# A change to a kernel

A Trainium2 kernel in raw Bass. Each change is traced through the code before it is run; then its result is given, and at the end why.

## The inputs

From the reference program:

~~~python
D_MODEL = 1024
BATCH = 1
SEQ = 512
DEPTH = 2
N_A = max(1, DEPTH // 2)
N_B = DEPTH - N_A
HGRN_HEADS = 8
HGRN_DK = D_MODEL // HGRN_HEADS
HGRN_DV = D_MODEL // HGRN_HEADS
HGRN_FDIM = HGRN_HEADS * HGRN_DK
HGRN_CHUNK = 16
SB_HEADS = 8
SB_HEAD_DIM = 128
SB_DIM = SB_HEADS * SB_HEAD_DIM
SB_QBLOCK = 128
PEER_HEADS = 4
PEER_NKEYS = 128
PEER_N = PEER_NKEYS * PEER_NKEYS
PEER_DK = 256
PEER_TOPK = 16
PEER_TOKEN_BLOCK = 128
NORM_EPS = 1e-6
DEPTH_2 = 1
H_A = 4
DK_A = 128
DV_A = 128
W_A = H_A * DV_A
CONV_W = 4
CHUNK = 64
H_B = 4
R_KV = 128
DV_B = 128
W_B = H_B * DV_B
H_IDX = 8
D_IDX = 64
TOPK_MAX = 256
Q_BLOCK = 128
N_BUCKETS = 32
MAX_EXACT = 16
MAX_DIST = 128
EPS = 1e-6
SPLITS = (3 * W_A, W_A, H_A, H_A, H_B * R_KV, R_KV, W_B, H_IDX * D_IDX, D_IDX, H_IDX)
SPLIT_OFFSETS = (3072 // 2, 2048, 2052, 2056, 2568, 2696, 3208, 3720, 3784)
D_IN = 3792
_drawn_inputs = setup_inputs
def setup_inputs(seed=0):
    out = dict(first_inputs(seed))
    for name, value in second_inputs(seed + 1).items():
        if name != "x":
            out[name + "_2"] = value
    return out
def setup_inputs(seed=0):
    import zlib
    import numpy as np
    out = dict(_drawn_inputs(seed))
    spreads = {}
    factors = {'norm_mix_g': 5.547,
     'norm_ffn_g': 11.333,
     'hgrn_lb_logits': 3.596,
     'hgrn_onorm_g': 7.281,
     'kv_ada_b': 5.399,
     'kv_norm_g': 7.911,
     'final_norm_g': 2.695,
     'b_ada_2': 4.402,
     'g_gdn_2': 27.914,
     'g_kv_2': 8.0,
     'rel_bias_2': 2.828,
     'g_post_2': 10.834}
    for name, (base, spread) in spreads.items():
        noise = np.random.default_rng([zlib.crc32(name.encode()), seed]).standard_normal(out[name].shape)
        drawn = base * np.exp(spread * noise) if base else spread * noise
        out[name] = __import__('jax').numpy.asarray(drawn.astype(out[name].dtype))
    for name, factor in factors.items():
        out[name] = (out[name] * factor).astype(out[name].dtype)
    return out
~~~

## The kernel

This version passes the check below. Parts that the changes do not touch are left out, as marked.

~~~python
from contextlib import ExitStack
import concourse.bass as bass
from concourse import mybir
P = 128
T = 512
NT = T // P
D = 1024
ND = D // P
H = 8
CH = 16
NCH = P // CH
EPS = 1e-6
PH = 4
TOPK = 16
NKEYS = 128
NEXP = NKEYS * NKEYS
SLOTS = PH * TOPK
HA = 4
HB = 4
# ... lines 20 to 26 left out
WCOLS = 512
NRING = 3
VCOLS = 512
VK = 2
NVRING = 5
NPART = 2
# ... lines 33 to 38 stand in the diff
F32 = mybir.dt.float32
I32 = mybir.dt.int32
# ... lines 41 to 51 left out
MOD0, MOD1, MODK, MOD2, NMOD = 0, 48, 96, 112, 136
C_ID, C_ONE, C_GE, C_LE = 0, 1, 2, 3
NCONST = 4
class Chain:
    def __init__(self, eng, sem):
        self.eng, self.sem, self.n = eng, sem, 0
    def __call__(self, ins, but=0):
        self.n += 1
        ins.then_inc(self.sem, 1)
        if self.n > but:
            self.eng.wait_ge(self.sem, self.n - but)
def slab_plan():
# ... lines 64 to 75 stand in the diff
def vector_plan():
    wide = [("ada_w", 0, 6), ("ada_w", 1, 6), ("kv_ada_w", None, 2), ("w_ada_2", 0, 3)]
    return [(name, layer, c, k) for name, layer, n in wide for c in range(0, n * D, VCOLS) for k in range(0, ND, VK)]
# ... lines 79 to 81 left out
def build(nc, io, out, ctx):
    uses = {}
    def sbuf(stack, name, shape, dt=F32):
        uses[name] = uses.get(name, 0) + 1
        if uses[name] > 1:
            name = f"{name}_{uses[name]}"
        return stack.enter_context(nc.sbuf_tensor(name, shape, dt))
    spent = []
    def sems(stack, *names):
        some = [nc.alloc_semaphore(name=n) for n in names]
        stack.callback(spent.extend, some)
        return some
# ... lines 94 to 97 left out
    ps = ctx.enter_context(nc.psum_tensor("ps", [P, 8, 512], F32))
# ... lines 99 to 101 left out
    mod = sbuf(ctx, "mod", [P, NMOD])
    lb = sbuf(ctx, "lb", [P, 2, H])
    h = sbuf(ctx, "h", [P, NT, D])
    xT = sbuf(ctx, "xT", [P, ND, T])
    rows = sbuf(ctx, "rows", [P, 4, D])
    ring = sbuf(ctx, "ring", [P, NRING, ND, WCOLS])
    ident, ones = const[:, C_ID, :], const[:, C_ONE, :]
    suffix, prefix = const[:, C_GE, :], const[:, C_LE, :]
    below, upto, causal = imask[:, 0, :], imask[:, 1, :], imask[:, 2, :]
    def v(name, i=0, n=None):
        a, m = VEC[name]
        return vec[:, a + i:a + i + (m if n is None else n)]
    plan = slab_plan()
    kept_of, first_of = [], {}
# ... lines 116 to 128 stand in the diff
        return ring[:, i % NRING]
# ... lines 130 to 136 stand in the diff
    v_loaded = sems(ctx, *[f"v_loaded{i}" for i in range(NVRING)])
    def load_vslab(eng, i):
        if i < len(vslabs):
            eng.dma_start(vring[:, i % NVRING].rearrange("p k n -> p (k n)"), io["vslabs"][i]).then_inc(v_loaded[i % NVRING], 16)
    def project(name, slab_jobs, vectors=(), after=None, beside=None, banks=range(6)):
        jobs = [(i, job) for i, js in slab_jobs for job in js]
# ... lines 143 to 155 left out
                def _(sp):
                    for i, _ in slab_jobs:
                        n = last_job[i]
                        sp.wait_ge(filled, n + 1)
                        sp.wait_ge(taken[jobs[n][1][1]], order[jobs[n][1][1]].index(n) + 1)
                        load_slab(sp, i + NRING)
                    if nv and not jobs:
                        sp.wait_ge(part_sum, VK * (nv - 4))
                        for i in range(NRING):
                            load_slab(sp, i)
                @block.gpsimd
                def _(pool):
                    for m in range(nv):
                        pool.wait_ge(part_sum, VK * (m + 1))
                        load_vslab(pool, v0 + m + NVRING)
# ... lines 171 to 200 left out
                def _(act):
                    step = Chain(act, act_step)
                    for n, (i, (mms, eng, evac)) in enumerate(jobs):
                        if eng == "act":
                            act.wait_ge(filled, n + 1)
                            evac(nc.scalar, ps[:, banks[n % NBANK], :], step).then_inc(act_out, 1)
                        if beside:
                            beside["act"](act, n)
# ... lines 209 to 262 left out
    def func_out(dst, func, scale=1.0):
# ... lines 264 to 266 left out
    def norm_to_xT(name, mods, work=None):
# ... lines 268 to 309 left out
                def _(pe):
                    for k in range(ND):
                        for t in range(NT):
                            if k == 0:
                                pe.wait_ge(scaled, t + 1)
                            mm = nc.tensor.transpose(ps[:, k, P * t:P * t + P], xn[:, t, P * k:P * k + P], ident)
                        mm.then_inc(turned, 1)
    def root(act, n, x, root_in, root_mid, root_out):
        act.wait_ge(root_in, n + 1)
        nc.scalar.activation(x, x, ACT.Ln).then_inc(root_mid, 1)
        act.wait_ge(root_mid, n + 1)
        nc.scalar.activation(x, x, ACT.Exp, scale=-0.5).then_inc(root_out, 1)
    LOG, CUM, EXPS, PREP, REACH = range(5)
    TURN, OUT, SUM, ROOT, GATE = range(REACH + NCH + 1, REACH + NCH + 6)
# ... lines 324 to 329 left out
    def hgrn_half(st, p, tl, q_all, f_all, v_all, g_all):
# ... lines 331 to 340 left out
        ss = sbuf(st, f"hg{p}_ss", [P, H])
# ... lines 342 to 418 left out
        def dve_side(dve):
# ... lines 420 to 430 left out
            for s in range(HSTEPS):
                for u, k in hgrn_at.get(s, []):
# ... lines 433 to 493 left out
                    elif k == SUM:
                        dve.wait_ge(o_out, 2 * u + 2)
                        step(ve.tensor_reduce(ss[:], f_of[t], AX.X, ALU.add))
                        ve.tensor_scalar(ss[:], ss[:], 1.0 / P, EPS, ALU.mult, ALU.add).then_inc(root_in, 1)
                    elif k == GATE:
                        dve.wait_ge(root_out, u + 1)
                        step(ve.tensor_tensor(q_of[t], q_of[t], ss[:].unsqueeze(2).broadcast_to([P, H, P]), ALU.mult))
                        if t < NT - 1:
                            dve.wait_ge(st_done, u + 1)
# ... lines 503 to 509 stand in the diff
            if not made:
                made.append(side(eng))
            if n >= lag:
                next(made[0], None)
            if n == 31:
                for _ in made[0]:
                    pass
# ... lines 517 to 613 stand in the diff
        asks = [(0, -4, -2)] if p else [(0, -7, -5), (1, -4, -2)]
        stages = {"product": 0, "take": 2, "soft": 2, "top": 4, "sums": 4, "total": 7, "expo": 8, "output": 9, "return": 11}
        at = {"mean": 2, "root": 2, "scale": 3}
        jobs, s = [], 4
# ... lines 618 to 633 left out
        steps = s + 2 * H + 3
# ... lines 635 to 652 left out
        plan = side_plan(p)
# ... lines 654 to 670 left out
    def mix_side(st, p, z, sp_, mask, qr, other_read, finished, bank_free):
        k_all, vs_all = ring[:, 1], ring[:, 2].rearrange("p k n -> p (k n)").rearrange("p (t d) -> p t d", t=NT)
        c0 = 2 * P * p
        own = slice(c0, c0 + 2 * P)
        q_in = xT[:, :, 2 * P - c0:4 * P - c0]
        wide = lambda x: x.rearrange("p (a b) -> p a b", b=2 * P)
        xn = lambda t: q_in[:, 4 * t:4 * t + 4, :]
        width = [2 * P if n <= 2 * p else P for n in range(2 * p + 2)]
        total = sum(width)
# ... lines 680 to 686 stand in the diff
         added, ask_out, made, z_out, small, logs, sp_ready, cs_done, z_sum, weights, o_done, o_out, dve_s) = sems(
# ... lines 688 to 960 left out
    def second_side(st, p, half, whole, frow, frow_loaded, other_read=None, finished=None):
        c0 = 2 * P * p
        own = slice(c0, c0 + 2 * P)
# ... lines 964 to 970 stand in the diff
        (squared, root_in, root_mid, root_out, normed, scaled, turned, turn_act, turn_dve, job_done, act_out, dve_out, dve_s) = sems(
# ... lines 972 to 974 left out
        gain, scale, shift = v("pre_g"), mod[:, MOD2 + 8:MOD2 + 16], mod[:, MOD2:MOD2 + 8]
# ... lines 976 to 1045 left out
        def dve_side(dve):
            step = Chain(dve, dve_s)
            ve = nc.vector
            for s in range(SECOND_STEPS):
# ... lines 1050 to 1068 left out
                for n in second_evac_at.get(s, []):
# ... lines 1070 to 1077 left out
                    elif kind in ON_DVE:
# ... lines 1079 to 1087 left out
                        else:
# ... lines 1089 to 1097 left out
                            ins = ve.scalar_tensor_tensor(half["qkv"][:, i, :], raw[:, 3:3 + 2 * P], cw[:, 3, i:i + 1], tap[:, 0, :],
                                                          ALU.mult, ALU.add)
# ... lines 1100 to 1110 stand in the diff
            hot = sbuf(st, "hot", [P, SLOTS, TOPK])
            cand = hot[:].rearrange("p (h k) i -> p h (k i)", h=PH)
# ... lines 1113 to 1129 left out
            landed = sems(st, *[f"landed{i}" for i in range(GRING)])
            (keys_loaded, made, made_out, scored, taken, routed, dotted, gelu_done, diag_ready, used_pe, sum_out, best_ready,
             exps, shared, dve_s, iota_ready, moved, eye_ready, gated, finished, frow_loaded) = sems(st, *["peer_" + x for x in (
                "keys", "made", "made_out", "scored", "taken", "routed", "dotted", "gelu", "diag", "used_pe", "sum_out", "best",
                "exps", "shared", "dve", "iota", "moved", "eye", "gated", "finished", "frow")])
            table = io["peer_uv"].rearrange("l n d -> (l n) d")
# ... lines 1136 to 1141 stand in the diff
            for w in range(NW):
                if w < NT:
# ... lines 1144 to 1146 left out
            def made_by(w):
                return number["back", w, 1] + 1
            make_at, take_at, score_at = {}, {}, {}
            for w in range(1, NW):
# ... lines 1151 to 1155 left out
                elif w in COLD:
                    at = SLOTS * (w - 1) + SIDE_END
                for m in range(2):
# ... lines 1159 to 1165 stand in the diff
                if half:
# ... lines 1167 to 1179 stand in the diff
                    while done[p] < until:
                        next(programs[p])
# ... lines 1182 to 1270 left out
            with nc.Block() as block:
# ... lines 1272 to 1290 stand in the diff
                            pe.wait_ge(sides[(w - NT) // 2]["ask_out"], H)
# ... lines 1292 to 1296 left out
                    def make(kind, w, m, half):
                        j = number[kind, w, m]
                        bank = 2 + j % 2
                        if half == 0 or kind == "back":
                            if j >= 2:
                                pe.wait_ge(made_out, j - 1)
                            if kind == "back" or w:
# ... lines 1304 to 1309 stand in the diff
                            for k in range(ND):
                                mm = nc.tensor.matmul(ps[:, bank, P * half:P * half + P], slab(Q0_SLABS[g])[:, k, c:c + P],
# ... lines 1312 to 1354 left out
                def _(act):
# ... lines 1356 to 1371 left out
                    def move(w):
                        act.wait_ge(used_pe, SLOTS * (w + 1))
                        for i in range(2):
                            here = slice(HALF * i, HALF * i + HALF)
                            for g in range(2):
                                there = slice(HALF * (i ^ g), HALF * (i ^ g) + HALF)
                                nc.scalar.activation(xk[here, w % 2, 512 * g:512 * g + 512], ps[there, i, :], ACT.Copy).then_inc(moved, 1)
                    for m in range(NQ):
                        take("query", 0, m)
                    for m in range(2):
# ... lines 1382 to 1388 stand in the diff
                            act.wait_ge(shared, shared_by(w, k // TOPK))
                        act.wait_ge(dotted, n + 1)
                        nc.scalar.activation(gelu_of[:, n % 2, :], eye2[:], ACT.Gelu, scale=hid[:, w % 2, k:k + 1]).then_inc(gelu_done, 1)
# ... lines 1392 to 1404 left out
                def _(dve):
                    step = Chain(dve, dve_s)
# ... lines 1407 to 1412 stand in the diff
                        dve.wait_ge(finished, w + 1)
                    nc.vector.tensor_tensor(eye2[:], ident[:, 0:HALF], ident[:, HALF:P], ALU.add).then_inc(eye_ready, 1)
                    pieces = route(0, step)
# ... lines 1416 to 1422 stand in the diff
                            dve.wait_ge(made_out, made_by(w))
                        row_in = got[:, n % GRING, 0, :]
# ... lines 1425 to 1450 left out
    def second_half(halves, whole, gp_row, gain_b, ckvT, score, bias, bias_loaded):
        with ExitStack() as st:
# ... lines 1453 to 1462 left out
            (row_loaded, loaded, wide_ready, brow_done, brow_out, brow_stored, gp_ready, diag_ready, summed, gp_out, squared, normed,
             ckv_turned, dve_s, root_in, root_mid, root_out, frow_seen) = sems(
                st, *["sh_" + x for x in (
# ... lines 1466 to 1472 stand in the diff
            pieces = search(st, halves, whole["ik"], whole["iw"], score, 24, (side["act_out"], 5))
# ... lines 1474 to 1476 left out
            with nc.Block(no_gpsimd_drain=True) as block:
                @block.sync
                def _(sp):
                    sp.sem_inc(frow_seen, 16)
                    sp.dma_start(gain_b[:, 0:136], io["rowvec"][0:1, D:D + 136].broadcast_to([P, 136])).then_inc(row_loaded, 16)
                    for i in range(NSMALL, NSECOND):
                        sp.wait_ge(side["job_done"], i - NSMALL + 1)
                        load_small(sp, q0 + i)
                @block.gpsimd
                def _(pool):
                    pool.dma_start(hot[:], io["by_bucket"]).then_inc(loaded, 16)
                    pool.dma_start(rbias[:], io["rel_bias"]).then_inc(loaded, 16)
                    pool.wait_ge(brow_out, 2 * HB)
                    pool.dma_start(scratch, brow[:]).then_inc(brow_stored, 16)
                    pool.wait_ge(brow_stored, 16)
                    pool.dma_start(bias[:], bass.AP(scratch.tensor, P - 1, [[HB * ZR - 1, P], [ZR, HB], [1, T]])).then_inc(bias_loaded, 16)
# ... lines 1493 to 1571 left out
        pair_made, rel_out, rel_used, best8, dve_s = sems(st, "pair_made", "rel_out", "rel_used", "best8", "search_dve")
# ... lines 1573 to 1634 left out
    def sparse(halves, ckv, ckvT, score, bias, bias_loaded):
        with ExitStack() as st:
# ... lines 1637 to 1647 left out
            LOGIT, PEAK, EXP, SHARE, TURN, SUM, VALUE = range(7)
# ... lines 1649 to 1652 left out
                def _(sp):
                    sp.dma_start(w_uv[:], io["w_uv_2"][0].rearrange("h r d -> r h d")).then_inc(loaded, 16)
                    sp.wait_ge(loaded, 16)
# ... lines 1656 to 1733 left out
    def delta(halves, ba, gain_b, gp_row):
        with ExitStack() as st:
# ... lines 1736 to 1747 left out
                def _(sp):
                    sp.dma_start(levels[:], io["levels"]).then_inc(levels_loaded, 16)
                    for g in range(2):
                        sp.dma_start(w_out[:, g].rearrange("p k n -> p (k n)"), io["slabs"][first_of["out2"] + g]).then_inc(w_out_loaded, 16)
# ... lines 1752 to 1773 left out
                def _(act):
                    nc.scalar.activation(beta[:], ba[:, :, 0:4], ACT.Exp, scale=-1.0).then_inc(pre_act, 1)
                    nc.scalar.activation(egc[:, 0, :], gain_b[:, 128:132], ACT.Exp).then_inc(pre_act, 1)
                    act.wait_ge(pre_ready, 2)
                    nc.scalar.activation(gt[:], gt[:], ACT.Exp, scale=-1.0).then_inc(pre_act, 1)
                    act.wait_ge(pre_act, 3)
                    nc.scalar.activation(gt[:], gt[:], ACT.Ln, bias=1.0).then_inc(pre_act, 1)
                    act.wait_ge(pre_ready, 4)
                    nc.scalar.activation(egc[:], gc[:], ACT.Exp)
                @block.tensor
                def _(pe):
                    pe.wait_ge(pre_ready, 3)
                    nc.tensor.matmul(ps[:, 0, 0:NG], prefix, g[:].rearrange("p t h -> p (t h)"), start=True,
                                     stop=True).then_inc(gc_done, 1)
# ... lines 1788 to 1810 left out
            RAW, ROW, SQUARE, EXPS, NORM, TOKEN, TURN, LA, EYE = range(9)
# ... lines 1812 to 1816 left out
            MIX = LAST + 1
# ... lines 1818 to 1889 left out
                                mm = nc.tensor.matmul(bank(t, 0)[:, a, :], tl["at"][:, a, :], tl["vn"][:, a, :], start=(t == 0),
                                                      stop=True)
# ... lines 1892 to 1956 left out
                def _(sp):
                    for t in range(NT):
                        sp.wait_ge(sigs[t % 2]["ready"], t // 2 + 1)
                        sp.dma_start(out[0, P * t:P * t + P, :], h[:, t, :]).then_inc(stored, 16)
                    sp.wait_ge(stored, 16 * NT)
# ... lines 1962 to 1975 left out
                            step(ve.tensor_tensor(tl["xn"], bank(t, 3), col3(gc[:, t, :]), ALU.subtract))
# ... lines 1977 to 1982 left out
                            ve.tensor_reduce(tl["ss"][:, 0, :], tl["lt"], AX.X, ALU.add)
                            step(ve.tensor_reduce(tl["ss"][:, 1, :], tl["at"], AX.X, ALU.add))
                            ve.tensor_scalar(tl["ss"], tl["ss"], EPS, None, ALU.add).then_inc(sg["root_in"], 1)
# ... lines 1986 to 2005 left out
                            ve.tensor_tensor(tl["at"], bank(t, 0), tl["decay"], ALU.mult)
# ... lines 2007 to 2009 left out
                            ve.tensor_tensor(tl["xn"], eye, bank(t, 1), ALU.subtract).then_inc(sg["x"], 1)
# ... lines 2011 to 2020 left out
                                ve.tensor_tensor(tl["xn"], tl["xn"], bank(t, 2), ALU.subtract)
# ... lines 2022 to 2034 left out
                            ve.tensor_scalar(ss[:, 0, :], ss[:, 0, :], 1.0 / P, EPS, ALU.mult, ALU.add).then_inc(sg["root_in"], 1)
# ... lines 2036 to 2047 left out
                            ve.tensor_scalar(one, one, 1.0 / D, EPS, ALU.mult, ALU.add).then_inc(sg["root_in"], 1)
# ... lines 2049 to 2056 left out
                            ve.tensor_tensor(h[:, t, 512:1024], h[:, t, 512:1024], parts[1], ALU.add).then_inc(sg["ready"], 1)
# ... lines 2058 to 2065 left out
                def _(sp):
                    sp.dma_start(vec[:], io["vec"]).then_inc(loaded, 16)
                    sp.dma_start(const[:], io["const"]).then_inc(loaded, 16)
                    sp.dma_start(imask[:], io["imask"]).then_inc(loaded, 16)
                    sp.dma_start(h[:], io["x"][0].rearrange("(t p) d -> p t d", p=P)).then_inc(h_loaded, 16)
                    sp.wait_ge(loaded, 48)
                    sp.wait_ge(h_loaded, 16)
                @block.gpsimd
                def _(pool):
                    for i in range(NVRING):
                        load_vslab(pool, i)
                @block.scalar
                def _(act):
                    act.wait_ge(loaded, 48)
                    nc.scalar.activation(e[:, 0, :], v("c", 0, 16), ACT.Exp, scale=-1.0).then_inc(powers, 1)
                    act.wait_ge(shifted, 1)
                    nc.scalar.activation(e[:, 1, :], e[:, 1, :], ACT.Exp).then_inc(powers, 1)
# ... lines 2083 to 2099 left out
    with ExitStack() as st:
        q_all = sbuf(st, "q_all", [P, H, T])
        f_all = sbuf(st, "f_all", [P, H, T])
        v_all = sbuf(st, "v_all", [P, NT, D])
# ... lines 2104 to 2110 left out
                    step(nc.vector.tensor_tensor(mod[:, a:b], ps[:, 7, a:b], v("bias", a, b - a), ALU.add))
# ... lines 2112 to 2147 left out
        with ExitStack() as st_b:
            tl = dict(own_tiles, logf=quarter(xT, 2), cum=quarter(xT, 3), qd0=quarter(q_all, 0), kd0=quarter(q_all, 1),
                      ke0=quarter(f_all, 0), qd1=quarter(f_all, 1), kd1=flat_tile(g_all[:, 0, :]), ke1=flat_tile(g_all[:, 1, :]))
# ... lines 2151 to 2190 stand in the diff
    whole = {"ik": kept[:, 0:T], "ckv": kept[:, 512:1024].rearrange("p (t x) -> p t x", t=NT),
             "ba": kept[:, 1024:1056].rearrange("p (t x) -> p t x", t=NT),
# ... lines 2193 to 2198 left out
    half_a = {"qkv": four(slot1[:, 0:3072]), "z_a": four(slot1[:, 3072:4096]), "z_b": four(slot2[:, 0:1024]),
              "q_b": four(slot2[:, 1024:2048]), "iq": four(slot2[:, 2048:3072]), "raw": slot2[:, 3072:3331],
              "tap": four(slot2[:, 3331:3843])}
    with ExitStack() as st:
# ... lines 2203 to 2209 stand in the diff
    import numpy as np
# ... lines 2211 to 2213 left out
    def cols(x, n):
# ... lines 2215 to 2259 left out
~~~

## The check

Each version is built for the chip and then run in the instruction-level simulator with its race detector on. The run must end, and the outputs must be finite and agree with the reference within bounds. A version can fail by a data race, a semaphore race, a deadlock, NaN or inf, wrong values, a read of memory that it has not written, or a refusal by the build. The simulator fills memory that was never written with NaN and refuses most reads of bytes that still belong to an earlier tile. The race detector takes semaphore waits and drains, with what follows from them, as order. Queue order serves between TensorE's matmuls and transposes, except in the row-tile case below; on another engine it does not order a compute instruction's write after an earlier compute instruction's read, whatever the distance. It also counts as data races, when nothing orders them, two engines on one PSUM bank and 32-partition quadrant, reads included; two matmuls from different row tiles of one tiling mode into one bank and quadrant; and two Pool instructions in which different Q7 cores both read or both write the same 16 partitions, the cores being counted from each operand's start partition. A wait on an engine's compute instruction covers its earlier compute instructions. Most reads of SBUF or PSUM bytes last written under another tensor's name are refused, padding included.

## Change 1, to the kernel above

~~~diff
--- before.py
+++ after.py
@@ -33,6 +33,8 @@
 NSMALL = 4
 SMALLS = 40
 NSECOND = 31
+MIX_Q = 2 * ND
+SECOND_Q = MIX_Q + 2 * SMALLS
 GRING = 8
 NDIAG = 4
 HALF = P // 2
@@ -64,12 +66,13 @@
     def cut(name, layer, n):
         return [(name, layer, [(WCOLS * i, WCOLS)]) for i in range(n)]
     plan = {"hgrn_in": cut("hgrn_w_in", 0, 8),
-            "hgrn_out": cut("hgrn_w_out", 0, 2), "peer_q0": cut("peer_w_q", 0, 2),
+            "peer_q0": cut("peer_w_q", 0, 2),
             "out2": cut("w_out_2", 0, 2)}
     return plan
 def small_plan():
     wide = [("kv_w", None, 2), ("sb_w_q", 0, 1), ("sb_w_out", 0, 1), ("peer_w_q", 1, 1)]
-    some = [(name, layer, [(c, P)]) for name, layer, n in wide for c in range(0, n * D, P)]
+    some = [("hgrn_w_out", 0, [(c, P)]) for c in range(0, D, P)]
+    some += [(name, layer, [(c, P)]) for name, layer, n in wide for c in range(0, n * D, P)]
     second = [[(2048, 8), (3784, 8)], [(2568, P)], [(3720, 64), (3720, 64)]]
     second += [[(c + P * i, P)] for c, n in ((3208, 4), (0, 12), (1536, 4), (2056, 4), (2696, 4)) for i in range(n)]
     return some + [("w_in_2", 0, pieces) for pieces in second]
@@ -116,13 +119,13 @@
     for key, some in plan.items():
         first_of[key] = len(kept_of)
         kept_of += some
-    in0, out0, q0 = (list(range(first_of[key], first_of[key] + len(plan[key]))) for key in ("hgrn_in", "hgrn_out", "peer_q0"))
-    slabs = in0 + in0 + [q0[0], out0[0], out0[1], None, q0[1]]
-    OUT_SLABS, Q0_SLABS = (17, 18), (16, 20)
+    in0, q0 = (list(range(first_of[key], first_of[key] + len(plan[key]))) for key in ("hgrn_in", "peer_q0"))
+    slabs = in0 + in0 + q0
+    Q0_SLABS = (16, 17)
     w_loaded = sems(ctx, *[f"w_loaded{i}" for i in range(NRING)])
     w_parts = [16 * (i // NRING + 1) for i in range(len(slabs))]
     def load_slab(eng, i):
-        if i >= len(slabs) or slabs[i] is None:
+        if i >= len(slabs):
             return
         eng.dma_start(ring[:, i % NRING].rearrange("p k n -> p (k n)"), io["slabs"][slabs[i]]).then_inc(w_loaded[i % NRING], 16)
     def slab(i):
@@ -130,7 +133,12 @@
     s_loaded = sems(ctx, *[f"s_loaded{i}" for i in range(NSMALL)])
     sring = ring[:, 0].rearrange("p k n -> p (k n)").rearrange("p (b k n) -> p b k n", b=NSMALL, k=ND)
     def load_small(eng, q):
-        i = q % SMALLS if q < 2 * SMALLS else SMALLS + (q - 2 * SMALLS) % NSECOND
+        if q < MIX_Q:
+            i = q % ND
+        elif q < SECOND_Q:
+            i = ND + (q - MIX_Q) % SMALLS
+        else:
+            i = ND + SMALLS + (q - SECOND_Q) % NSECOND
         eng.dma_start(sring[:, q % NSMALL].rearrange("p k n -> p (k n)"), io["small"][i]).then_inc(
             s_loaded[q % NSMALL], 16)
     vslabs = vector_plan()
@@ -503,7 +511,7 @@
                         ve.tensor_tensor(head(v_all[:, t, :]), q_of[t], head(g_all[:, t, :]), ALU.mult).then_inc(gated, 1)
                         dve.wait_ge(gated, u + 1)
                 yield
-        return {"pe": pe_side, "act": act_side, "dve": dve_side}
+        return {"pe": pe_side, "act": act_side, "dve": dve_side, "gated": gated}
     def paced(side, lag):
         made = []
         def beside(eng, n):
@@ -517,97 +525,160 @@
         return beside
     def beside_hgrn(mine, fill):
         for s, _ in enumerate(mine):
-            if s >= 2 and s % 2 == 0:
+            if s:
                 next(fill, None)
         for _ in fill:
             pass
-    BACK_TURN, BACK_JOB, BACK_STEPS = 3, 5, 16
-    def back_half(st, p, v_all, made_rows, h_ready):
+    def front_half(st, p, spread, tmp, xn, ss, norm_a, first_rows, last_rows, h_ready=None, turn=None):
         own = slice(2 * P * p, 2 * P * p + 2 * P)
-        gain = v("onorm_g")
-        spread = sbuf(st, f"hb{p}_spread", [P, ND, P])
-        tmp = sbuf(st, f"hb{p}_tmp", [P, WCOLS])
-        diag_ready, summed, row_out, turned, turn_act, turn_dve, job_done, added, dve_s = sems(
-            st, *[f"hb{p}_{x}" for x in ("diag_ready", "summed", "row_out", "turned", "turn_act", "turn_dve", "job_done", "added", "dve")])
         cols = [mod[:, MOD0 + 16:MOD0 + 24], mod[:, MOD0 + 40:MOD0 + 48],
                 mod[:, MOD1 + 16:MOD1 + 24], mod[:, MOD1 + 40:MOD1 + 48]]
-        jobs = [(g, t) for g in range(2) for t in range(2)]
+        gain, scale, shift = v("ffn_g", 0, 8), mod[:, MOD0 + 32:MOD0 + 40], mod[:, MOD0 + 24:MOD0 + 32]
+        made = first_rows + last_rows
+        (diag_ready, summed, row_out, job_done, added, squared, root_in, root_mid, root_out, scaled, turned, turn_act, turn_dve,
+         dve_s) = sems(st, *[f"fr{p}_{x}" for x in (
+             "diag_ready", "summed", "row_out", "job_done", "added", "squared", "root_in", "root_mid", "root_out", "scaled", "turned",
+             "turn_act", "turn_dve", "dve")])
+        row_at = {3 * i: i for i in range(len(first_rows))}
+        s = 3 * len(first_rows) if turn is None else 5
+        JOB = s
+        NORM = JOB + 2 * ND + 4
+        STEPS = NORM + 8
+        row_at |= {STEPS + 3 * i: len(first_rows) + i for i in range(len(last_rows))}
+        STEPS += 3 * len(last_rows)
         def pe_side(pe):
-            for s in range(BACK_STEPS):
-                if s == 1:
-                    for n, i in enumerate(made_rows):
-                        pe.wait_ge(diag_ready, n + 1)
-                        if n:
-                            pe.wait_ge(row_out, n)
-                        for g in range(2):
-                            mm = nc.tensor.matmul(ps[:, 4 + g, :], ones, spread[:, 4 * g:4 * g + 4, :], start=True, stop=True)
-                        mm.then_inc(summed, 1)
-                if s == BACK_TURN:
-                    pe.wait_ge(row_out, len(made_rows))
-                    for k in range(ND):
-                        for t in range(2):
-                            c = 2 * P * (k % 2) + P * t
-                            mm = nc.tensor.transpose(ps[:, 4 + k // 2, c:c + P], v_all[:, 2 * p + t, P * k:P * k + P], ident)
-                        if k % 2:
-                            mm.then_inc(turned, 1)
-                if s >= BACK_JOB and s < BACK_JOB + 2 * len(jobs):
-                    n, part = divmod(s - BACK_JOB, 2)
-                    g, t = jobs[n]
-                    if n == 0 and part == 0:
+            for s in range(STEPS):
+                if s - 1 in row_at:
+                    n = row_at[s - 1]
+                    pe.wait_ge(diag_ready, n + 1)
+                    if n:
+                        pe.wait_ge(row_out, n)
+                    if n == len(first_rows):
                         pe.wait_ge(turn_act, 4)
                         pe.wait_ge(turn_dve, 4)
-                    if t == 0 and part == 0:
-                        i = OUT_SLABS[g]
-                        pe.wait_ge(w_loaded[i % NRING], w_parts[i])
-                    c0 = 2 * P * p + P * t
-                    for k in range(4 * part, 4 * part + 4):
-                        mm = nc.tensor.matmul(ps[:, 4 + n, :], xT[:, k, c0:c0 + P], slab(OUT_SLABS[g])[:, k, :],
+                    for g in range(2):
+                        mm = nc.tensor.matmul(ps[:, 4 + g, :], ones, spread[:, 4 * g:4 * g + 4, :], start=True, stop=True)
+                    mm.then_inc(summed, 1)
+                if s == 3 and turn is not None:
+                    pe.wait_ge(row_out, len(first_rows))
+                    turn["pe"](pe)
+                if JOB <= s < JOB + 2 * ND:
+                    n, part = divmod(s - JOB, 2)
+                    if part == 0:
+                        if n == 0:
+                            pe.wait_ge(row_out, len(first_rows))
+                            if turn is not None:
+                                pe.wait_ge(turn["act_out"], 4)
+                                pe.wait_ge(turn["dve_out"], 4)
+                        if n >= 4:
+                            pe.wait_ge(added, n - 3)
+                        q = ND * p + n
+                        pe.wait_ge(s_loaded[q % NSMALL], 16 * (q // NSMALL + 1))
+                    w = sring[:, (ND * p + n) % NSMALL]
+                    c0 = 2 * P * p + P * part
+                    for k in range(ND):
+                        mm = nc.tensor.matmul(ps[:, 4 + n % 4, P * part:P * part + P], xT[:, k, c0:c0 + P], w[:, k, :],
                                               start=(k == 0), stop=(k == ND - 1))
                     if part:
                         mm.then_inc(job_done, 1)
+                if s in (NORM + 4, NORM + 5):
+                    pe.wait_ge(scaled, 2)
+                    for j in range(2 * (s - NORM - 4), 2 * (s - NORM - 4) + 2):
+                        for k in range(2):
+                            for t in range(2):
+                                mm = nc.tensor.transpose(ps[:, 4 + j, P * (2 * k + t):P * (2 * k + t) + P],
+                                                         xn[:, t, P * (2 * j + k):P * (2 * j + k) + P], ident)
+                        mm.then_inc(turned, 1)
                 yield
         def act_side(act):
-            for s in range(BACK_STEPS):
-                if s == 2:
-                    for n, i in enumerate(made_rows):
-                        act.wait_ge(summed, n + 1)
-                        nc.scalar.activation(rows[:, i, :], ps[:, 4:6, :].rearrange("p a b -> p (a b)"), ACT.Copy).then_inc(row_out, 1)
-                if s == BACK_TURN + 1:
-                    for k in range(4):
-                        act.wait_ge(turned, k // 2 + 1)
-                        nc.scalar.activation(xT[:, k, own], ps[:, 4 + k // 2, 2 * P * (k % 2):2 * P * (k % 2) + 2 * P], ACT.Copy,
-                                             scale=gain[:, k:k + 1]).then_inc(turn_act, 1)
+            for s in range(STEPS):
+                if s - 2 in row_at:
+                    n = row_at[s - 2]
+                    act.wait_ge(summed, n + 1)
+                    nc.scalar.activation(rows[:, made[n], :], ps[:, 4:6, :].rearrange("p a b -> p (a b)"), ACT.Copy).then_inc(row_out, 1)
+                if s == 4 and turn is not None:
+                    turn["act"](act)
+                if s == NORM:
+                    act.wait_ge(added, ND)
+                    for t in range(2):
+                        ins = nc.scalar.activation(xn[:, t, :], h[:, 2 * p + t, :], ACT.Square, accum_out=ss[:, t:t + 1])
+                    ins.then_inc(squared, 1)
+                if s == NORM + 2:
+                    nc.scalar.preload_act_table_set("natural_log_exp_and_others")
+                    root(act, 0, ss, root_in, root_mid, root_out)
+                if s in (NORM + 6, NORM + 7):
+                    for j in range(2 * (s - NORM - 6), 2 * (s - NORM - 6) + 2):
+                        act.wait_ge(turn_dve, j + 1)
+                        nc.scalar.activation(xT[:, 2 * j, own], ps[:, 4 + j, 0:2 * P], ACT.Identity, bias=shift[:, 2 * j:2 * j + 1],
+                                             scale=norm_a[:, 2 * j:2 * j + 1]).then_inc(turn_act, 1)
                 yield
         def dve_side(dve):
             step = Chain(dve, dve_s)
             ve = nc.vector
-            for s in range(BACK_STEPS):
-                if s == 1:
-                    for n, i in enumerate(made_rows):
-                        if n:
-                            dve.wait_ge(summed, n)
-                        ve.tensor_tensor(spread[:], ident.unsqueeze(1).broadcast_to([P, ND, P]),
-                                         cols[i].unsqueeze(2).broadcast_to([P, ND, P]), ALU.mult).then_inc(diag_ready, 1)
-                if s == BACK_TURN + 1:
-                    for k in range(4, ND):
-                        dve.wait_ge(turned, k // 2 + 1)
-                        ve.tensor_scalar(xT[:, k, own], ps[:, 4 + k // 2, 2 * P * (k % 2):2 * P * (k % 2) + 2 * P], gain[:, k:k + 1],
-                                         None, ALU.mult).then_inc(turn_dve, 1)
-                if s >= BACK_JOB + 3 and (s - BACK_JOB - 3) % 2 == 0 and (s - BACK_JOB - 3) // 2 < len(jobs):
-                    n = (s - BACK_JOB - 3) // 2
-                    g, t = jobs[n]
-                    here = h[:, 2 * p + t, WCOLS * g:WCOLS * g + WCOLS]
+            for s in range(STEPS):
+                if s in row_at:
+                    n = row_at[s]
+                    if n:
+                        dve.wait_ge(summed, n)
+                    ve.tensor_tensor(spread, ident.unsqueeze(1).broadcast_to([P, ND, P]),
+                                     cols[made[n]].unsqueeze(2).broadcast_to([P, ND, P]), ALU.mult).then_inc(diag_ready, 1)
+                if s == 4 and turn is not None:
+                    turn["dve"](dve)
+                if s >= JOB + 3 and (s - JOB - 3) % 2 == 0 and (s - JOB - 3) // 2 < ND:
+                    n = (s - JOB - 3) // 2
+                    here = h[:, 2 * p:2 * p + 2, P * n:P * n + P]
                     dve.wait_ge(job_done, n + 1)
                     if n == 0 and h_ready is not None:
                         dve.wait_ge(h_ready, 16)
+                        dve.wait_ge(row_out, 1)
                     if n:
                         dve.wait_ge(added, n)
-                    if n == 0 and p == 0:
-                        dve.wait_ge(row_out, 1)
-                    step(ve.tensor_tensor(tmp[:], ps[:, 4 + n, :], rows[:, 0, WCOLS * g:WCOLS * g + WCOLS], ALU.mult))
-                    ve.tensor_tensor(here, here, tmp[:], ALU.add).then_inc(added, 1)
+                    step(ve.tensor_tensor(tmp, ps[:, 4 + n % 4, 0:2 * P].rearrange("p (t x) -> p t x", t=2),
+                                          rows[:, 0, P * n:P * n + P].unsqueeze(1).broadcast_to([P, 2, P]), ALU.mult))
+                    ve.tensor_tensor(here, here, tmp, ALU.add).then_inc(added, 1)
+                if s == NORM + 1:
+                    step(ve.tensor_scalar(norm_a, scale, 1.0, None, ALU.add))
+                    step(ve.tensor_tensor(norm_a, norm_a, gain, ALU.mult))
+                    dve.wait_ge(squared, 1)
+                    ve.tensor_scalar(ss, ss, 1.0 / D, EPS, ALU.mult, ALU.add).then_inc(root_in, 1)
+                if s == NORM + 3:
+                    dve.wait_ge(root_out, 1)
+                    for t in range(2):
+                        ve.tensor_scalar(xn[:, t, :], h[:, 2 * p + t, :], ss[:, t:t + 1], None, ALU.mult).then_inc(scaled, 1)
+                if s in (NORM + 6, NORM + 7):
+                    for j in range(2 * (s - NORM - 6), 2 * (s - NORM - 6) + 2):
+                        k = 2 * j + 1
+                        dve.wait_ge(turned, j + 1)
+                        ve.tensor_scalar(xT[:, k, own], ps[:, 4 + j, 2 * P:4 * P], norm_a[:, k:k + 1], shift[:, k:k + 1],
+                                         ALU.mult, ALU.add).then_inc(turn_dve, 1)
                 yield
-        return {"pe": pe_side, "act": act_side, "dve": dve_side, "job_done": job_done}
+        return {"pe": pe_side, "act": act_side, "dve": dve_side, "job_done": job_done, "turn_act": turn_act, "turn_dve": turn_dve,
+                "row_out": row_out, "steps": STEPS}
+    def turn_half(st, p, v_all, ready=None):
+        own = slice(2 * P * p, 2 * P * p + 2 * P)
+        gain = v("onorm_g")
+        turned, act_out, dve_out = sems(st, *[f"tu{p}_{x}" for x in ("turned", "act", "dve")])
+        def pe_part(pe):
+            if ready is not None:
+                for sem, n in ready:
+                    pe.wait_ge(sem, n)
+            for k in range(ND):
+                for t in range(2):
+                    c = 2 * P * (k % 2) + P * t
+                    mm = nc.tensor.transpose(ps[:, 4 + k // 2, c:c + P], v_all[:, 2 * p + t, P * k:P * k + P], ident)
+                if k % 2:
+                    mm.then_inc(turned, 1)
+        def act_part(act):
+            for k in range(4):
+                act.wait_ge(turned, k // 2 + 1)
+                nc.scalar.activation(xT[:, k, own], ps[:, 4 + k // 2, 2 * P * (k % 2):2 * P * (k % 2) + 2 * P], ACT.Copy,
+                                     scale=gain[:, k:k + 1]).then_inc(act_out, 1)
+        def dve_part(dve):
+            for k in range(4, ND):
+                dve.wait_ge(turned, k // 2 + 1)
+                nc.vector.tensor_scalar(xT[:, k, own], ps[:, 4 + k // 2, 2 * P * (k % 2):2 * P * (k % 2) + 2 * P], gain[:, k:k + 1],
+                                        None, ALU.mult).then_inc(dve_out, 1)
+        return {"pe": pe_part, "act": act_part, "dve": dve_part, "act_out": act_out, "dve_out": dve_out}
     SMALL_OF = {"key": 0, "value": H, "query": 2 * H, "back": 3 * H, "ask": 4 * H}
     def side_plan(p):
         each, pitch = (1 if p else 2), 6
@@ -680,7 +751,7 @@
         plan = side_plan(p)
         each, at = plan["each"], plan["at"]
         last_g = H // each
-        q0 = SMALLS * p
+        q0 = MIX_Q + SMALLS * p
         ss = sbuf(st, f"mx{p}_ss", [P, 2])
         norm_a = sbuf(st, f"mx{p}_norm_a", [P, 3, ND])
         (squared, root_in, root_mid, root_out, scaled, turned, turn_act, turn_dve, job_done, key_out, value_out, query_out,
@@ -964,7 +1035,7 @@
         other = xT[:, :, 2 * P - c0:4 * P - c0]
         wide = lambda x: x.rearrange("p (a b) -> p a b", b=2 * P)
         xn = lambda t: other[:, 4 * t:4 * t + 4, :]
-        q0 = 2 * SMALLS + NSECOND * p
+        q0 = SECOND_Q + NSECOND * p
         raw, tap, halo = half["raw"], half["tap"], whole["halo"]
         cw = v("conv").rearrange("p (j c) -> p j c", j=4)
         ss, norm_a = whole["ss"][:, p, :], whole["norm_a"][:, p, :]
@@ -1100,11 +1171,9 @@
                         ins.then_inc(dve_out, 1)
                 yield
         return {"pe": pe_side, "act": act_side, "dve": dve_side, "job_done": job_done, "act_out": act_out, "dve_out": dve_out}
-    def peers(qr, z, sp_, mask, half_a, whole):
+    def peers(qr, kept, z, sp_, mask, half_a, whole):
         with ExitStack() as st:
             got = sbuf(st, "got", [P, GRING, 2, D])
-            norm_to_xT("p0", [(xT, v("ffn_g", 0, 8), mod[:, 32:40], mod[:, 24:32])],
-                       work=got[:, 0:NT // 2].rearrange("p a b d -> p (a b) d"))
             xk = sbuf(st, "xk", [P, 2, D])
             keys = sbuf(st, "keys", [P, 2 * PH, NKEYS])
             sc = rows[:, 0, :].rearrange("p (g n) -> p g n", g=2 * PH)
@@ -1136,6 +1205,7 @@
             NW = 2 * NT
             NQ = PH
             SIDE_END = 53
+            LATE_AT, LATE_END = 15, 50
             COLD = (0, NT, NT + 2)
             order = [(w, k) for w in range(NW) for k in range(SLOTS)]
             jobs = []
@@ -1159,7 +1229,7 @@
                     make_at[at + m] = ("back", w, m, 1)
                 score_at[at + 3] = w
                 if w < NT - 1:
-                    at += 18 if w == 1 else 7
+                    at = LATE_END + 1 if w == 1 else at + 7
                     for m in range(NQ):
                         make_at[at + 2 * m], make_at[at + 2 * m + 1] = ("query", w + 1, m, 0), ("query", w + 1, m, 1)
             for n, (kind, w, m, half) in make_at.items():
@@ -1167,13 +1237,18 @@
                     take_at[n + 1] = (kind, w, m)
             sides = [mix_side(st, 0, z, sp_, mask, qr, (made, made_by(3)), (finished, 2), (taken, 4)),
                      mix_side(st, 1, z, sp_, mask, qr, (made, made_by(5)), (finished, 4), (taken, 6)),
-                     second_side(st, 0, half_a, whole, rows[:, 1, :], frow_loaded, (made, made_by(7)), (finished, 6))]
+                     second_side(st, 0, half_a, whole, rows[:, 1, :], frow_loaded, (made, made_by(7)), (finished, 6)),
+                     front_half(st, 1, kept[:, 0:D].rearrange("p (k x) -> p k x", k=ND),
+                                kept[:, D:D + 2 * P].rearrange("p (t x) -> p t x", t=2), rows[:, 2:4, :],
+                                kept[:, D + 2 * P:D + 2 * P + 2], kept[:, D + 2 * P + 2:D + 2 * P + 10], [1], [2, 3])]
+            late = sides[3]
             side_steps = {}
             for p, first in ((0, 2), (1, 4)):
                 slots = [SLOTS * w + k for w in (first, first + 1) for k in range(7 if w == first else 3, SLOTS if w == first else SIDE_END)]
                 side_steps |= {n: (p, done) for n, done in zip(slots, side_pace(p, len(slots)))}
             slots = [SLOTS * w + k for w in (6, 7) for k in range(7 if w == 6 else 3, SLOTS - 1)]
             side_steps |= {n: (2, done) for n, done in zip(slots, second_pace(len(slots)))}
+            side_steps |= {n: (3, -(-late["steps"] * (n - LATE_AT + 1) // (LATE_END - LATE_AT))) for n in range(LATE_AT, LATE_END)}
             def run_side(programs, done, n):
                 if n in side_steps:
                     p, until = side_steps[n]
@@ -1272,19 +1347,20 @@
                 @block.sync
                 def _(sp):
                     sp.dma_start(keys[:], io["keysT"][0].rearrange("g k n -> k g n")).then_inc(keys_loaded, 16)
-                    for q in range(NSMALL):
-                        load_small(sp, q)
+                    for i in range(ND):
+                        sp.wait_ge(late["job_done"], i + 1)
+                        load_small(sp, ND + i + NSMALL)
                     sp.wait_ge(scored, NT)
                     sp.dma_start(keys[:], io["keysT"][1].rearrange("g k n -> k g n")).then_inc(keys_loaded, 16)
                     for i in range(2 * SMALLS + NSECOND):
                         sp.wait_ge(sides[i // SMALLS]["job_done"], i % SMALLS + 1)
-                        load_small(sp, i + NSMALL)
+                        load_small(sp, MIX_Q + i + NSMALL)
                         if i == 2 * SMALLS - 1:
                             sp.wait_ge(finished, NT)
                             sp.dma_start(rows[:, 1, :], io["rowvec"][0:1, 0:D].broadcast_to([P, D])).then_inc(frow_loaded, 16)
                 @block.tensor
                 def _(pe):
-                    programs, side_done = [side["pe"](pe) for side in sides], [0, 0, 0]
+                    programs, side_done = [side["pe"](pe) for side in sides], [0, 0, 0, 0]
                     def scores(w):
                         pe.wait_ge(made_out, made_by(w) if w else NQ)
                         if w in COLD and w:
@@ -1304,6 +1380,10 @@
                                 pe.wait_ge(taken, max(w, 1))
                         if kind == "query":
                             g = m * 2 // NQ
+                            if w == 2 and half == 0 and m == 0:
+                                pe.wait_ge(late["turn_act"], 4)
+                                pe.wait_ge(late["turn_dve"], 4)
+                                pe.wait_ge(late["row_out"], 3)
                             if w == 0 and half == 0 and m % (NQ // 2) == 0:
                                 pe.wait_ge(w_loaded[Q0_SLABS[g] % NRING], w_parts[Q0_SLABS[g]])
                             c = P * (2 * m % PH + half)
@@ -1382,7 +1462,7 @@
                         take("back", 0, m)
                     exp_gates(0, 0)
                     act.wait_ge(eye_ready, 1)
-                    programs, side_done = [side["act"](act) for side in sides], [0, 0, 0]
+                    programs, side_done = [side["act"](act) for side in sides], [0, 0, 0, 0]
                     for n, (w, k) in enumerate(order):
                         i = n % NDIAG
                         if k % TOPK == 0 and (w in COLD or k == 0):
@@ -1407,6 +1487,8 @@
                     def finish(w):
                         t, mine = w % NT, xk[:, w % 2, :]
                         dve.wait_ge(moved, 4 * (w + 1))
+                        if w == 0:
+                            dve.wait_ge(late["row_out"], 3)
                         nc.vector.tensor_tensor(mine, mine, rows[:, 2 * (w // NT) + 1, :], ALU.mult).then_inc(gated, 1)
                         dve.wait_ge(gated, w + 1)
                         nc.vector.tensor_tensor(h[:, t, :], h[:, t, :], mine, ALU.add).then_inc(finished, 1)
@@ -1416,7 +1498,7 @@
                     for piece in pieces[:FIRST]:
                         piece()
                     pieces = pieces[FIRST:]
-                    programs, side_done = [side["dve"](dve) for side in sides], [0, 0, 0]
+                    programs, side_done = [side["dve"](dve) for side in sides], [0, 0, 0, 0]
                     for n, (w, k) in enumerate(order):
                         if k == 0:
                             pieces += route(w + 1, step) if w < NW - 1 else []
@@ -1466,7 +1548,7 @@
                     "row_loaded", "loaded", "wide_ready", "brow_done", "brow_out", "brow_stored", "gp_ready", "diag_ready", "summed",
                     "gp_out", "squared", "normed", "ckv_turned", "dve", "root_in", "root_mid", "root_out", "frow")])
             side = second_side(st, 1, half_b, whole, rows[:, 1, :], frow_seen)
-            q0 = 2 * SMALLS + NSECOND
+            q0 = SECOND_Q + NSECOND
             ckv = whole["ckv"]
             SQUARE, MEAN, NORM, TURN, TURNED, GATE_A, GATE_QKV = 20, 22, 24, 25, 27, 14, 56
             PIECE = 30
@@ -2151,40 +2233,34 @@
             tl |= {n: sbuf(st_b, "hg_" + n, [P, H, P])[:] for n in ("reach1", "reach2")}
             h_again, = sems(st_b, "h_again")
             side = hgrn_half(st_b, 1, tl, q_all, f_all, v_all, g_all)
-            back = back_half(st_b, 0, v_all, [0], h_again)
+            turn_a = turn_half(st_b, 0, v_all)
+            spread = sbuf(st_b, "fr_spread", [P, ND, P])
+            tmp = sbuf(st_b, "fr_tmp", [P, 2, P])
+            fr_ss, fr_norm = sbuf(st_b, "fr_ss", [P, 2]), sbuf(st_b, "fr_norm_a", [P, ND])
+            front = front_half(st_b, 0, spread[:], tmp[:], v_all[:, 0:2, :], fr_ss[:], fr_norm[:], [0], [], h_again, turn_a)
+            turn_b = turn_half(st_b, 1, v_all, [(side["gated"], 2), (front["turn_act"], 4), (front["turn_dve"], 4)])
             with nc.Block(no_gpsimd_drain=True) as block:
                 @block.sync
                 def _(sp):
                     sp.dma_start(h[:], io["x"][0].rearrange("(t p) d -> p t d", p=P)).then_inc(h_again, 16)
+                    for q in range(NSMALL):
+                        load_small(sp, q)
+                    for i in range(ND):
+                        sp.wait_ge(front["job_done"], i + 1)
+                        load_small(sp, i + NSMALL)
                     sp.wait_ge(h_again, 16)
                 @block.tensor
                 def _(pe):
-                    beside_hgrn(side["pe"](pe), back["pe"](pe))
+                    beside_hgrn(side["pe"](pe), front["pe"](pe))
+                    turn_b["pe"](pe)
                 @block.scalar
                 def _(act):
-                    beside_hgrn(side["act"](act), back["act"](act))
+                    beside_hgrn(side["act"](act), front["act"](act))
+                    turn_b["act"](act)
                 @block.vector
                 def _(dve):
-                    beside_hgrn(side["dve"](dve), back["dve"](dve))
-        with ExitStack() as st_c:
-            back = back_half(st_c, 1, v_all, [1, 2, 3], None)
-            with nc.Block(no_gpsimd_drain=True) as block:
-                @block.sync
-                def _(sp):
-                    sp.wait_ge(back["job_done"], 2)
-                    load_slab(sp, OUT_SLABS[0] + NRING)
-                @block.tensor
-                def _(pe):
-                    for _ in back["pe"](pe):
-                        pass
-                @block.scalar
-                def _(act):
-                    for _ in back["act"](act):
-                        pass
-                @block.vector
-                def _(dve):
-                    for _ in back["dve"](dve):
-                        pass
+                    beside_hgrn(side["dve"](dve), front["dve"](dve))
+                    turn_b["dve"](dve)
     recycle()
     z = sbuf(ctx, "sb_z", [P, 2, 7 * P])
     kept = z[:].rearrange("p a b -> p (a b)")
@@ -2203,7 +2279,7 @@
         qr = sbuf(st, "qr", [P, 2 * PH, 2 * P])
         sp_ = sbuf(st, "sb_sp", [P, 7 * P])
         mask = sbuf(st, "sb_mask", [P, 3 * P])
-        peers(qr, z, sp_, mask, half_a, whole)
+        peers(qr, kept, z, sp_, mask, half_a, whole)
         recycle()
     second_block(half_a, whole)
 def kernel(**inputs):
~~~

### Trace

1. Hunks in order.
- Constants: `MIX_Q` = 16, `SECOND_Q` = 96.
- `slab_plan`: `hgrn_out` leaves. `small_plan`: eight 128-column pieces of `hgrn_w_out` go in front.
- `slabs`: 18 entries, `Q0_SLABS` = (16, 17), and the `None` case goes.
- `load_small`: new index map for the ring in `ring[:, 0]`.
- `hgrn_half` also returns `gated`. `beside_hgrn` advances the fill at every step after the first.
- `back_half` gives way to `front_half` (gate row, out projection, residual, norm, turn into `xT`, on banks 4 to 7) and `turn_half`.
- `q0` of `mix_side` and `second_side` moves.
- `peers`: `norm_to_xT` goes, `kept` comes in, and a fourth side `late` runs at n = 15..49. Query 2 and `finish(0)` get waits, and the sync loads change.
- The block around the second HGRN half runs front 0 and both turns. The `st_c` block goes.

2. Ring slots. Slabs 16 and 17 go to slots 1 and 2. `load_slab(sp, i + NRING)` issues them at i = 13 and 14, and i = 15 asks for 18, which returns. Their targets are 16 * (16//3 + 1) = 96 and 16 * (17//3 + 1) = 96. Slot 0 last holds slab 15, read by the HGRN projection in an earlier block. The small ring may then take slot 0 in the later block.

3. Small counts. The HGRN block loads q = 0..3, then 4..11 behind `front["job_done"]` 1..8. `peers` loads 12..19 behind `late["job_done"]` 1..8, then `MIX_Q + i + NSMALL` = 20 onward. Job n of front 1 reads q = 8 + n and waits for `16 * (q // NSMALL + 1)`: 48 for q = 8, 64 for q = 15. Mix 0 starts at q = 16, weight index 8, and `SECOND_Q` gives index 48. Each slot is reloaded only after the job that read it, so these counts agree.

4. Front 0 by hand. `row_at` = {0: 0}, `JOB` = 5, `NORM` = 25, `STEPS` = 33. The spread is written at s = 0, summed into banks 4 and 5 at s = 1, and copied to `rows[:, 0]` at s = 2. The turn waits for `row_out` 1 before it uses banks 4 to 7. Job 0 waits for the turn's `act_out` and `dve_out` at 4. Job 4 reuses bank 4 after `added` 1, and job 7 reuses bank 7 after `added` 4. Does DVE see the gate row? `dve.wait_ge(row_out, 1)` stands at job 0, beside the `h_again` wait.

5. Front 0 norm. ACT squares into `v_all[:, 0:2]` after `added` 8. That follows `job_done` 8, and so PE's turn reads of those rows. DVE overwrites `xn` after `squared` and `root_out`. PE transposes after `scaled` 2, which also covers DVE's reads of banks 4 to 7. ACT reads bank 4 + j only after `turn_dve` j + 1, so two readers never share a bank there.

6. Turn 1. Does it start while `v_all[:, 2:4]` is still being made? PE waits for `(side["gated"], 2)`, incremented by the two writes into `v_all`, and for front 0's `turn_act` and `turn_dve` at 4, which free the banks. The old block boundary is replaced by these waits. The remaining HGRN accesses to the `xT` quarters are in left-out lines.

7. Late schedule. `SLOTS` = 4 * 16 = 64, so n = 15..49 lies wholly in w = 0, and the mix side starts at 128 + 7. No `side_steps` key is overwritten. `JOB` = 3, `NORM` = 23, and `STEPS` = 31 + 6 = 37. At n = 15 two steps are due, and at n = 49 the ceiling of 37 * 35 / 35 is 37, so the generators finish without overrun. Query 2 starts at n = 51, after `turn_act` 4, `turn_dve` 4 and `row_out` 3.

8. Late scratch. `kept[:, 0:D]` is spread, then 256 columns of tmp, 2 of ss and 8 of norm. Each is written in `front_half` before it is read, under the name of `z`. `rows[:, 2:4]` holds `xn` and later takes gate rows 2 and 3. `summed` 2 follows the `turned` transposes on PE, so the copy into row 2 comes after the last read. `rows[:, 1]` is made at late's s = 0 to 2 and `finish(0)` waits for `row_out` 3.

9. Which gate row does late's residual multiply by? Its lists are `[1], [2, 3]`, so it makes rows 1, 2 and 3. DVE nevertheless reads `rows[:, 0, P * n:P * n + P]`. Row 0, the mixing gate from `MOD0 + 16`, was made only by front 0 in the HGRN block. Inside `peers` stands `sc = rows[:, 0, :].rearrange("p (g n) -> p g n", g=2 * PH)`: the same 1024 floats are the score buffer of the router.

10. Are scores in it before late reads? DVE makes `pieces = route(0, step)` and runs `pieces[:FIRST]` before the loop over `order`. Tokens of w = 0 must be routed before their gather and dot steps. Late's first residual is at its s = 6, reached at n = 20: ceil(37 * 6 / 35) = 7 steps done. By then row 0 holds scores of block 0, or already of block 1. The exact instruction that fills `sc` is left out, but the alias and its role are printed. In the old order both halves' residuals had ended by the end of `st_c`, before `peers` took row 0.

11. Consequence: for token blocks 2 and 3, `here = here + projection * rows[:, 0]` scales by router scores instead of the gate. Column group n takes score group n, on every schedule. `h` for 256 tokens is wrong; it feeds the FFN norm, the keys and values of the next layer and the output. No wait can repair this, because the gate is never rebuilt. `rows` is one tensor name and its bytes are written, so the read itself is not refused.

12. Could a race report come earlier? The late read sits in `step(...)`, which waits for its own completion on DVE, so a later DVE write of `sc` would be ordered. Banks 4 to 7: `front_half` has no wait on `taken`, while mix 0 is given `(taken, 4)`. Late's first matmul waits for `diag_ready` from DVE's n = 15, which would cover takes earlier in DVE's program. Where scores 1 lie and are taken is in left-out lines, so this stays possible but unproved.

13. Could the values leave the finite range? If the routing replaces found maxima in `sc` by a huge negative number, the square could overflow. That instruction is not printed, so finite wrong numbers remain the likelier form.

14. Weighing: ring counts, front 0, turn 1 and the late schedule close on printed waits. The certain fault is the reuse of row 0, a gate read after `sc` has overwritten it. The forecast is wrong values, with overflow or an unseen bank conflict as lesser possibilities.

Verdict before the run: it gives wrong values (chance of passing: 6 in 100).

### Result

The version produced NaN or inf.

~~~text
NonfiniteError: sb_z has 1988 nonfinite elements, 6.06689453125%
~~~

## Trying a fix

Steps 9 and 13 found it. 1988 at 6.06689453125% makes 32768 elements, or 128 by 256: the size of late's `tmp` in `sb_z`, likely overflowed by replaced maxima. Late must rebuild the gate; row 2 is free until `xn`.

~~~diff
--- before.py
+++ after.py
@@ -530,5 +530,5 @@
         for _ in fill:
             pass
-    def front_half(st, p, spread, tmp, xn, ss, norm_a, first_rows, last_rows, h_ready=None, turn=None):
+    def front_half(st, p, spread, tmp, xn, ss, norm_a, first_rows, last_rows, h_ready=None, turn=None, gate=0):
         own = slice(2 * P * p, 2 * P * p + 2 * P)
         cols = [mod[:, MOD0 + 16:MOD0 + 24], mod[:, MOD0 + 40:MOD0 + 48],
@@ -596,5 +596,5 @@
                     n = row_at[s - 2]
                     act.wait_ge(summed, n + 1)
-                    nc.scalar.activation(rows[:, made[n], :], ps[:, 4:6, :].rearrange("p a b -> p (a b)"), ACT.Copy).then_inc(row_out, 1)
+                    nc.scalar.activation(rows[:, made[n] or gate, :], ps[:, 4:6, :].rearrange("p a b -> p (a b)"), ACT.Copy).then_inc(row_out, 1)
                 if s == 4 and turn is not None:
                     turn["act"](act)
@@ -635,5 +635,5 @@
                         dve.wait_ge(added, n)
                     step(ve.tensor_tensor(tmp, ps[:, 4 + n % 4, 0:2 * P].rearrange("p (t x) -> p t x", t=2),
-                                          rows[:, 0, P * n:P * n + P].unsqueeze(1).broadcast_to([P, 2, P]), ALU.mult))
+                                          rows[:, gate, P * n:P * n + P].unsqueeze(1).broadcast_to([P, 2, P]), ALU.mult))
                     ve.tensor_tensor(here, here, tmp, ALU.add).then_inc(added, 1)
                 if s == NORM + 1:
@@ -1241,5 +1241,5 @@
                      front_half(st, 1, kept[:, 0:D].rearrange("p (k x) -> p k x", k=ND),
                                 kept[:, D:D + 2 * P].rearrange("p (t x) -> p t x", t=2), rows[:, 2:4, :],
-                                kept[:, D + 2 * P:D + 2 * P + 2], kept[:, D + 2 * P + 2:D + 2 * P + 10], [1], [2, 3])]
+                                kept[:, D + 2 * P:D + 2 * P + 2], kept[:, D + 2 * P + 2:D + 2 * P + 10], [0, 1], [2, 3], gate=2)]
             late = sides[3]
             side_steps = {}
@@ -1384,5 +1384,5 @@
                                 pe.wait_ge(late["turn_act"], 4)
                                 pe.wait_ge(late["turn_dve"], 4)
-                                pe.wait_ge(late["row_out"], 3)
+                                pe.wait_ge(late["row_out"], 4)
                             if w == 0 and half == 0 and m % (NQ // 2) == 0:
                                 pe.wait_ge(w_loaded[Q0_SLABS[g] % NRING], w_parts[Q0_SLABS[g]])
@@ -1489,5 +1489,5 @@
                         dve.wait_ge(moved, 4 * (w + 1))
                         if w == 0:
-                            dve.wait_ge(late["row_out"], 3)
+                            dve.wait_ge(late["row_out"], 4)
                         nc.vector.tensor_tensor(mine, mine, rows[:, 2 * (w // NT) + 1, :], ALU.mult).then_inc(gated, 1)
                         dve.wait_ge(gated, w + 1)
~~~

Late now sums the mixing gate into row 2. PE's `row_out` 2 wait and `job_done` order that copy before DVE's reads, and `added` 8 orders the reads before ACT squares into `xn`. Row 2's final gate comes last, as before. `JOB` becomes 6 and `STEPS` 40, still ending at n = 49, and both outside waits count 4. A conflict on banks 4 to 7 with left-out score lines remains the main risk. Chance of passing: 70 in 100.

The patched version passed the check.

The run confirms that late's residual needs a live gate in place of row 0, and the left-out score lines gave no bank conflict. It does not prove that replaced maxima caused the overflow, a guess at left-out lines. The fault is cured, though not run on a chip, for one more row sum and three steps. Row 3 would serve too. "Row 2's final gate comes last" is false: `[2, 3]` makes row 3 after it.

## Why change 1 failed

The rule: a row must keep its gate until its last reader, or that reader must find the gate in another place, written there before it reads. Before the change both `back_half` calls read row 0 in blocks that ended before `peers` began, so the alias `sc` met no reader of the gate. A chip would be harmed too (not run), since the code multiplies by whatever the router left in row 0, and no wait brings the gate back.

The trace in hindsight. Steps 9 to 11 reached the cause; the class went wrong in steps 11 and 13. Step 11 took row 0 to hold ordinary scores ("scales by router scores"), and step 13 raised the overflow and then called finite numbers "the likelier form". Step 13 also placed the overflow at the norm's square, while the size in the message points to the product before it.

The replacing line is not printed, but `TOPK` = 16 is. The Trainium skill's VectorE page gives `Max8` eight comparators, and its PSUM page names the pair `MATCH_VALUE_LOAD` + `MATCH_REPLACE_8`. Sixteen maxima therefore suggest one round of replacing eight in each group, by something below any score. If that number lies near the fp32 limit, its product with a projection can overflow. Step 14 should have ranked that first.

The bank conflict left open in step 12 was not reported. In the patched version late's first matmul still waits for `diag_ready` from DVE's n = 15, and the check passed; whether that wait is what orders the score lines stays open, since they are left out.

To carry over. When work moves into a phase that reuses a buffer under another name, check each value it still reads against that phase's aliases; where the alias is a top-k score buffer, ask whether it holds sentinel values before choosing between wrong values and overflow.
